# A change to a kernel

A Trainium2 kernel in raw Bass. Each change is traced through the code before it is run; then its result is given, and at the end why.

## The inputs

From the reference program:

~~~python
D_MODEL = 1024
BATCH = 1
SEQ = 1024
DEPTH = 1
N_META = 16
HEAD_DIM = 64
ATTN_HEADS = 8
ATTN_WIDTH = ATTN_HEADS * HEAD_DIM
CONV_WIDTH = D_MODEL - ATTN_WIDTH
CONV_GROUPS = CONV_WIDTH // HEAD_DIM
CONV_K = 3
BLOCK_Q = 128
N_EXPERT_GROUPS = 4
EXPERTS_PER_GROUP = 8
N_EXPERTS = N_EXPERT_GROUPS * EXPERTS_PER_GROUP
TOP_K = 2
D_EXPERT = 512
EXPERT_BLOCK = 128
EPS = 1e-6
MASK_VALUE = -1e30
SPLIT_SIZES = (ATTN_WIDTH, ATTN_WIDTH, ATTN_WIDTH, ATTN_HEADS, CONV_WIDTH, CONV_WIDTH, CONV_WIDTH)
PROJ_COLS = sum(SPLIT_SIZES)
SPLIT_POINTS = tuple(int(p) for p in np.cumsum(SPLIT_SIZES)[:-1])
kernel_name = "hymba_fox_shortconv_hiermoe_block"
_drawn_inputs = setup_inputs
def setup_inputs(seed: int = 0) -> dict:
    key = jax.random.key(seed)
    ks = jax.random.split(key, 20)
    def nrm(k, shape, scale):
        return jax.random.normal(k, shape, jnp.float32) * scale
    return {
        "x": nrm(ks[0], (BATCH, SEQ, D_MODEL), 1.0),
        "meta_tokens": nrm(ks[1], (N_META, D_MODEL), 1.0),
        "norm_mix_g": 1.0 + nrm(ks[2], (DEPTH, D_MODEL), 0.02),
        "w_in": nrm(ks[3], (DEPTH, D_MODEL, PROJ_COLS), D_MODEL ** -0.5),
        "b_forget": jax.random.uniform(ks[4], (DEPTH, ATTN_HEADS), jnp.float32, 1.0, 5.0),
        "q_norm_g": 1.0 + nrm(ks[5], (DEPTH, HEAD_DIM), 0.02),
        "k_norm_g": 1.0 + nrm(ks[6], (DEPTH, HEAD_DIM), 0.02),
        "conv_w": nrm(ks[7], (DEPTH, CONV_K, CONV_WIDTH), CONV_K ** -0.5),
        "attn_out_g": 1.0 + nrm(ks[8], (DEPTH, ATTN_WIDTH), 0.02),
        "conv_out_g": 1.0 + nrm(ks[9], (DEPTH, CONV_WIDTH), 0.02),
        "w_out": nrm(ks[10], (DEPTH, D_MODEL, D_MODEL), D_MODEL ** -0.5),
        "norm_ffn_g": 1.0 + nrm(ks[11], (DEPTH, D_MODEL), 0.02),
        "w_router_group": nrm(ks[12], (DEPTH, D_MODEL, N_EXPERT_GROUPS), D_MODEL ** -0.5),
        "b_router_group": nrm(ks[13], (DEPTH, N_EXPERT_GROUPS), 0.01),
        "w_router_expert": nrm(ks[14], (DEPTH, D_MODEL, N_EXPERTS), D_MODEL ** -0.5),
        "b_router_expert": nrm(ks[15], (DEPTH, N_EXPERTS), 0.01),
        "w_gate": nrm(ks[16], (DEPTH, N_EXPERTS, D_MODEL, D_EXPERT), D_MODEL ** -0.5),
        "w_up": nrm(ks[17], (DEPTH, N_EXPERTS, D_MODEL, D_EXPERT), D_MODEL ** -0.5),
        "w_down": nrm(ks[18], (DEPTH, N_EXPERTS, D_EXPERT, D_MODEL), D_EXPERT ** -0.5),
    }
def setup_inputs(seed=0):
    import zlib
    import numpy as np
    out = dict(_drawn_inputs(seed))
    spreads = {}
    factors = {'q_norm_g': 3.452,
     'k_norm_g': 3.147,
     'attn_out_g': 3.227,
     'conv_out_g': 3.105,
     'norm_ffn_g': 2.898,
     'b_router_group': 6.689,
     'b_router_expert': 5.342}
    for name, (base, spread) in spreads.items():
        noise = np.random.default_rng([zlib.crc32(name.encode()), seed]).standard_normal(out[name].shape)
        drawn = base * np.exp(spread * noise) if base else spread * noise
        out[name] = __import__('jax').numpy.asarray(drawn.astype(out[name].dtype))
    for name, factor in factors.items():
        out[name] = (out[name] * factor).astype(out[name].dtype)
    return out
~~~

## The kernel

This version passes the check below. Parts that the changes do not touch are left out, as marked.

~~~python
import concourse.bass as bass
from concourse import mybir
from contextlib import ExitStack
F32 = mybir.dt.float32
BF16 = mybir.dt.bfloat16
I32 = mybir.dt.int32
U32 = mybir.dt.uint32
F32R = mybir.dt.float32r
ALU = mybir.AluOpType
ACT = mybir.ActivationFunctionType
AX = mybir.AxisListType
P = 128
D = 1024
KT = D // P
# ... lines 15 to 21 left out
CW = D - AW
CT = CW // P
# ... lines 24 to 27 left out
NE = 32
# ... lines 29 to 39 left out
WC = 8 + NE
# ... lines 41 to 52 left out
    def __init__(self, nc, at, end):
        self.nc, self.at, self.end = nc, at, end
    def __call__(self, name, shape, dt=F32):
        n = 1
        for s in shape[1:]:
            n *= s
        size = n * (2 if dt == BF16 else 4)
        t = self.nc.alloc_sbuf_tensor_at(name, list(shape), dt, offset=self.at)
        self.at += -(-size // 32) * 32
        assert self.at <= self.end, (name, self.at, self.end)
        return t
def first_step(r):
    return PAIRS * r + PAIRS + 2
PE_EXTRA = {(0, "a"): "N", (0, "d"): "M", (1, "c"): "W0", (1, "d"): "W1", (2, "c"): "U0", (2, "d"): "U1",
# ... lines 67 to 77 stand in the diff
R7, R6 = NT - 1, NT - 2
# ... lines 79 to 87 stand in the diff
XJOBS.insert(XJOBS.index(("N", META_STEP // PAIRS - 1)) + 1, ("MS", NT - 1))
TAIL_FROM = len(XJOBS)
XJOBS += PE_TAIL + [("PLACE", 0)]
XTURN = {job: n for n, job in enumerate(XJOBS)}
def x_bank(job):
    if job == ("G", R6):
        return 2
    n = XTURN[job] - TAIL_FROM - (XTURN[job] > XTURN[("G", R6)])
    return 5 if n > 0 and n % 2 else 7
def x_before(job):
    return max([n + 1 for n in range(XTURN[job]) if x_bank(XJOBS[n]) == x_bank(job)], default=0)
def ring_jobs():
    jobs = [("T", NT)] + [("T", t) for t in range(NT)]
    for c in range(CT):
# ... lines 102 to 134 left out
def build(nc, x, meta, g_mix, w_in, b_forget, gq, gk, conv_w, g_attn, g_conv, w_out, g_ffn,
          w_rg, b_rg, w_re, b_re, w_gate, w_up, w_down, out):
    ctx = ExitStack()
    with ctx:
        def sem(name):
            return ctx.enter_context(nc.semaphore(name))
        top = BASE + 212864
        small = Plan(nc, BASE, BASE + 24000)
        ident = small("ident", [P, P])
        maskf = small("maskf", [P, P])
        tri = small("tri", [P, P])
        tris = small("tris", [P, P])
        ones = small("ones", [P, P])
        blockones = small("blockones", [P, P])
        iota128 = small("iota128", [P, P])
        ones64 = small("ones64", [P, P], F32R)
        selr = small("selr", [H, CT, P], F32R)
# ... lines 152 to 159 stand in the diff
        bf_b = small("bf_b", [P, H])
        gqk_b = small("gqk_b", [P, 2, HD])
        br_b = small("br_b", [P, WC])
        stat = small("stat", [P, 2, H])
        ms = small("ms", [P, 4])
        negmax = small("negmax", [P, 2, 2])
        rowsum = small("rowsum", [P, 2, H])
        iotag = small("iotag", [P, NE])
        lgt = small("lgt", [P, WC])
        top8 = small("top8", [P, 2, 8])
        top8i = small("top8i", [P, 2, 8], U32)
        gsel = small("gsel", [P, 1])
        expid = small("expid", [P, 2, NT])
# ... lines 173 to 195 left out
        A0 = small.at
        p = Plan(nc, A0, top)
# ... lines 198 to 201 left out
        p.at = x_at + 4 * KT * AW
# ... lines 203 to 206 left out
        raw_b = Plan(nc, v_at, p.at)("raw_b", [P, KT, 3 * P])
        qT_at = p.at
        qT = p("qT", [P, PAIRS, T])
        ck_low = p("ck_low", [P, H // 2, KEYS])
        kT = p("kT", [P, PAIRS, KEYS])
        ck_high = p("ck_high", [P, H // 2, KEYS])
        p.at = qT_at + 66560
        kn_at = p.at
        c_ = Plan(nc, qT_at, kn_at)
        xin = c_("xin", [P, NT + 1, D])
        hn = c_("hn", [P, 2, D])
        sqj = c_("sqj", [P, D])
        part_end = c_.at
# ... lines 220 to 226 stand in the diff
        rsb = c_("rsb", [P, T])
        c_ = Plan(nc, qT_at, part_end)
        conv_parts = [[c_(f"w_{n}_{s}", [P, KT, 3 * P], F32R) for n in ("high", "low")] for s in range(2)]
        k_size, k_hole = 4 * KT * AW // 2, 4 * KT * 3 * P
        wk_low_0 = [Plan(nc, at, kn_at)(f"wk_low_0_{n}", [P, KT // 2, AW // 2], F32R)
                    for n, at in enumerate((qT_at + k_size, qT_at + 28672))]
        wk_high_0 = Plan(nc, qT_at + 20480, kn_at)("wk_high_0", [P, KT, AW // 2], F32R)
        k_parts = [[wk_high_0, wk_low_0],
                   [Plan(nc, qT_at + k_hole * m, kn_at)(f"wk_{n}_1", [P, KT, AW // 2], F32R)
                    for m, n in enumerate(("high", "low"))]]
        c_ = Plan(nc, conv_at, v_at)
        v_parts = [c_(f"wv_{n}", [P, KT, VC], F32R) for n in ("high", "low")]
        c_ = Plan(nc, x_at, conv_at)
# ... lines 240 to 254 left out
        u2sq = y_("u2sq", [P, D])
        raw_at = m_.at
        raw_c = m_("raw_c", [P, KT, VC])
        raw_z = Plan(nc, raw_at, top)("raw_z", [P, CT, D // 2])
        conv_h = Plan(nc, x_at, conv_at)("conv_h", [P, CT, T], F32R)
        conv_l = Plan(nc, part_end, kn_at)("conv_l", [P, CT, T], F32R)
        z_parts = [[Plan(nc, qT_at + 4 * KT * 3 * P * (2 * s + m), kn_at)(f"wz_{n}_{s}", [P, CT, D // 2], F32R)
                    for m, n in enumerate(("high", "low"))] for s in range(2)]
        zx = Plan(nc, conv_at, v_at)("zx", [P, NT, D // 2])
        Z0, K0, Q0, VB = CT + 1, CT + 3, CT + 5, CT + 6
        head_chunk = {("K", 0): K0, ("K", 1): K0 + 1, ("Q", 0): Q0, ("Q", 1): VB + 1}
        n_chunks = CT + 8
        chunk_raw = [(raw_a, raw_b)[u % 2] for u in range(CT + 1)] + [raw_z] * 2 + [raw_c] * 5
        chunk_parts = ([conv_parts[u % 2] for u in range(CT + 1)] + [z_parts[1], z_parts[0]] +
                       k_parts + [q_parts, v_parts, q_parts])
        tab = Plan(nc, conv_at - 8 * TABW, conv_at)("tab", [P, 2 * TABW], I32)
        lists_at = conv_at - 8 * TABW - 4 * 64
        o_ = Plan(nc, lists_at, conv_at)
        scol = o_("scol", [1, COLS], I32)
        a_ = Plan(nc, A0, conv_at)
# ... lines 275 to 282 stand in the diff
        probs = a_("probs", [P, 2, 2, KEYS])
        metas = a_("metas", [P, H, META])
        metamin = a_("metamin", [P, H])
        pT_odd = a_("pT_odd", [P, 2 * (NT + 1) * P])
        lgc = a_("lgc", [WC, P])
        row_codes = a_("row_codes", [P, NT])
        first_code = a_("first_code", [P, 2, FIXED])
        first_sum = a_("first_sum", [P, FIXED])
        first_rows = a_("first_rows", [P, FIXED], I32)
        assert a_.at <= lists_at
        ckT = Plan(nc, conv_at, v_at)("ckT", [H, KEYS])
        b_ = Plan(nc, conv_at, v_at)
        pT = [b_("pT_even", [P, 2 * (NT + 1) * P]), pT_odd]
        aT = Plan(nc, b_.at, v_at)("aT", [P, CT, P])
# ... lines 297 to 299 left out
        oc = Plan(nc, conv_at, v_at - 4 * 2 * D)
# ... lines 301 to 323 left out
        wd = w_("wd", [P, 2, FT, D])
# ... lines 325 to 328 left out
        f_ = Plan(nc, A0, lists_at)
# ... lines 330 to 339 left out
        e_ = Plan(nc, v_at - 4 * (2 * 2 * D), v_at)
        yb = e_("yb", [P, 2, D])
        xg = e_("xg", [P, 2, D])
        l_ = Plan(nc, v_at, top)
        h1t = l_("h1t", [P, NT, D])
        y0 = l_("y0", [P, NT, D])
        y1 = l_("y1", [P, NT, D])
        ps = ctx.enter_context(nc.psum_tensor("ps", [P, 8, 512], F32))
        OB = 6
        big = ps[:, :, :].rearrange("p b n -> p (b n)")
        def buf(job, width, rows=P):
# ... lines 351 to 354 left out
        dram_u2 = nc.dram_tensor("u2_rows", [2 * T, D], F32).ap()
        dram_part = nc.dram_tensor("conv_part_rows", [T, D], F32).ap()
        dram_ck = nc.dram_tensor("minus_cum_gates", [H * KEYS], F32).ap()
        dram_h1 = nc.dram_tensor("h1_rows", [T, D], F32).ap()
        ys = nc.dram_tensor("expert_rows", [2 * T, D], F32).ap()
# ... lines 360 to 393 left out
        heads_turned = sem("heads_turned")
        heads_out = sem("heads_out")
        x_made = sem("x_bank_made")
        x_used = sem("x_bank_used")
        ck_turned = sem("minus_cum_turned")
        ck_out = sem("minus_cum_out")
        ck_in = [sem("ck_low_in"), sem("ck_high_in")]
        ck_masked = [sem("ck_low_masked"), sem("ck_high_masked")]
        ck_back = [sem(f"ck_back_{c}") for c in range(PAIRS)]
        scores_made = sem("scores_made")
        first_meta = sem("meta_scores_of_even_heads")
        scores_taken = sem("scores_taken")
        probs_ready = sem("probs_ready")
        pt_made = sem("pt_made")
        pt_out = [sem("pt_out_even"), sem("pt_out_odd")]
        pv_done = sem("pv_done")
        o_taken = sem("o_taken")
# ... lines 411 to 418 stand in the diff
        wo_ready = sem("wo_ready")
        wo_in = sem("wo_in")
        wo_first_in = sem("wo_first_in")
        xr_in = sem("xr_in")
        u2rs_ready = sem("u2rs_ready")
        u2_ready = sem("u2_ready")
        rows_out = sem("u2_rows_out")
        h1_out = sem("h1_rows_out")
        route_ready = sem("route_ready")
        gate_ask = sem("gate_ask")
        both_ready = sem("both_ready")
        slot_ready = sem("slot_ready")
        slots_clear = sem("slot_table_clear")
# ... lines 432 to 466 left out
        def wait_x_made(eng, job):
            eng.wait_ge(x_made, XTURN[job] + 1)
        def wait_x_used(eng, job):
            eng.wait_ge(x_used, XTURN[job] + 1)
# ... lines 471 to 514 left out
        def _(sp):
# ... lines 516 to 520 left out
            def load_chunk(u):
# ... lines 522 to 529 left out
                elif u in (Z0, Z0 + 1):
                    sp.dma_start(raw_z[:, :, :], w_out[AW:, :].rearrange("(k p) c -> p k c", p=P)[
                        :, :, D // 2 * (u - Z0):D // 2 * (u - Z0 + 1)]).then_inc(win_in[u], 16)
# ... lines 533 to 565 left out
            for e in range(2):
                sp.dma_start(wg[:, e, :, :], w_gate[e].rearrange("(p k) f -> p k f", p=P)).then_inc(wg_in[e], 16)
                sp.dma_start(wu[:, e, :, :], w_up[e].rearrange("(p k) f -> p k f", p=P)).then_inc(wu_in[e], 16)
                if e:
                    wait_x_made(sp, ("L", NT - 1))
# ... lines 571 to 607 left out
        def _(pool):
# ... lines 609 to 617 left out
            for tile_, value in ((maskf, 0.0), (tri, 1.0), (tris, 1.0),
                                 (ones, 1.0), (sel, 0.0), (one_b, 1.0), (blockones, 0.0),
                                 (lf, 0.0), (fz, 0.0), (wr, 0.0), (br_b, NEG)):
# ... lines 621 to 644 left out
            pool.dma_start(wr[:, :, 0:NG], w_rg.rearrange("(k p) c -> p k c", p=P), **slow).then_inc(params, 16)
            pool.dma_start(wr[:, :, WC - NE:], w_re.rearrange("(k p) c -> p k c", p=P), **slow).then_inc(params, 16)
# ... lines 647 to 655 left out
            pool.dma_start(br_b[:, WC - NE:], b_re.partition_broadcast(P)).then_inc(params, 16)
# ... lines 657 to 660 left out
            def load_zx(part, n):
                ts, cols = slice(NT // 2 * n, NT // 2 * (n + 1)), slice(D // 2 * part, D // 2 * (part + 1))
# ... lines 663 to 666 left out
            for part in range(2):
                for t in range(NT):
                    n = t // (NT // 2)
                    wait_used(pool, ("Z", t, part))
                    pool.dma_start(dram_part[P * t:P * (t + 1), D // 2 * part:D // 2 * (part + 1)],
# ... lines 672 to 700 left out
            for i in range(NT):
                if 0 < i < NT - 1:
                    place(i - 1)
                elif i:
# ... lines 705 to 710 left out
                wait_x_used(pool, ("W1", i))
# ... lines 712 to 718 left out
            place(R6)
# ... lines 720 to 733 left out
            for s in range(2):
# ... lines 735 to 739 left out
                pool.sem_inc(yb_free, 1)
            pool.sem_inc(yb_free, 1)
# ... lines 742 to 759 left out
            def gather(b, s, n_idx):
# ... lines 761 to 763 left out
                pool.sem_inc(pool_pass, 1)
# ... lines 765 to 768 left out
            def scatter(b, s, n_idx):
# ... lines 770 to 772 left out
                pool.sem_inc(pool_pass, 1)
# ... lines 774 to 777 left out
            def free_result(s, n):
                pool.wait_ge(ys_out[s], 16 * n)
                pool.sem_inc(yb_free, 1)
# ... lines 781 to 800 left out
            pool.sem_inc(all_out, 1)
        @block.tensor
        def _(pe):
            mm = nc.tensor.matmul
# ... lines 805 to 818 left out
            def three(o, lhs, rhs, k, last=KT - 1):
                (a_high, a_low), (b_high, b_low) = lhs, rhs
                mm(o, a_high, b_high, start=(k == 0), stop=False)
                mm(o, a_high, b_low, start=False, stop=False)
                return mm(o, a_low, b_high, start=False, stop=(k == last))
# ... lines 824 to 826 left out
            def channels(kind, c):
# ... lines 828 to 831 left out
                for j in range(n_chunk):
                    for k in range(KT):
                        if kind == "C" and j == 0:
                            wait_half(c, k)
                        last = three(ps[:, 3 * side(job) + j, 0:size],
# ... lines 837 to 839 left out
            def conv_mean(c):
# ... lines 841 to 843 left out
                for j in range(2):
                    last = mm(ps[:, 3 * side(job) + j, :], blockones[:, :], ysq[:, 512 * j:512 * (j + 1)],
                              start=True, stop=True)
                done(job, last)
            def tokens(job, u):
# ... lines 849 to 851 left out
                for k in range(KT):
# ... lines 853 to 855 left out
                    last = three(ps[:, 3 * side(job), 0:n], [x_[:, k, a:a + P] for x_ in (uh, ul)],
                                 [weights(u, s, k, n) for s in range(2)], k)
                done(job, last)
            def turn_cum():
# ... lines 860 to 862 left out
                b0 = 3 * side(job)
                for t in range(NT):
                    nc.tensor.transpose(ps[0:H, b0 + t // 4, P * (t % 4):P * (t % 4 + 1)], cum[:, t, :], ident[:, :])
                done(job, nc.tensor.transpose(ps[0:H, b0 + 2, 0:META], cum[0:META, NT, :], ident[0:META, 0:META]))
# ... lines 867 to 877 left out
            def scores(u):
# ... lines 879 to 881 left out
                for b in range(first_key(i), width(i), 512):
                    n = min(width(i) - b, 512)
                    for a in range(2):
                        o = 1024 * a + b - first_key(i)
                        half_rows = slice(HD * a, HD * (a + 1))
                        last = mm(big[:, o:o + n], qT[half_rows, c, P * i:P * (i + 1)],
# ... lines 888 to 901 left out
            def times_v(u, part, parts):
# ... lines 903 to 909 left out
                for j in range(n * part // parts, n * (part + 1) // parts):
                    r, t = (META, NT) if j == 0 else (P, j - 1)
                    for a in range(2):
                        h = 2 * c + a
                        m = a * n + j
                        last = mm(ps[HD * a:HD * (a + 1), OB, P * c:P * (c + 1)], v[0:r, t, HD * h:HD * (h + 1)],
# ... lines 916 to 918 left out
            def extra(kind, i):
                job = (kind, i)
                if x_before(job):
                    pe.wait_ge(x_used, x_before(job))
                b0 = x_bank(job)
                if kind == "N":
                    pe.wait_ge(l2_ready, i + 1)
                    last = nc.tensor.transpose(ps[0:H, b0, 0:P], l2[:, :], ident[:, :])
                elif kind == "M":
                    pe.wait_ge(asql_ready, i + 1)
                    wait_x_used(pe, ("N", i))
                    mm(ps[:, b0, :], ones64[:, :], asqh[:, :], start=True, stop=False)
                    mm(ps[:, b0, :], ones64[:, :], asql[:, :], start=False, stop=False)
                    for c in range(CT):
                        o = ps[:, b0, P * c:P * (c + 1)]
                        mm(o, selr[:, c, :], l2Th[:, :], start=False, stop=False)
                        last = mm(o, selr[:, c, :], l2Tl[:, :], start=False, stop=(c == CT - 1))
                elif kind in ("W0", "W1"):
                    j = int(kind[1])
# ... lines 938 to 944 stand in the diff
                elif kind in ("U0", "U1"):
                    pe.wait_ge(u2_ready, i + 1)
                    for m in range(KT // 2):
                        k = KT // 2 * int(kind[1]) + m
                        last = nc.tensor.transpose(ps[:, b0, P * m:P * (m + 1)], u2[:, P * k:P * (k + 1)],
                                                   ident[:, :])
# ... lines 951 to 958 stand in the diff
                elif kind == "MS":
                    for a in range(2):
                        if a:
                            pe.wait_ge(first_meta, 1)
                        half_rows = slice(HD * a, HD * (a + 1))
                        for c in range(PAIRS):
                            last = mm(ps[:, b0, META * (2 * c + a):META * (2 * c + a + 1)],
                                      qT[half_rows, c, P * i:P * (i + 1)], kT[half_rows, c, 0:META],
                                      start=True, stop=True)
                        if a == 0:
                            last.then_inc(first_meta, 1)
                elif kind == "G":
                    pe.wait_ge(both_ready, i + 1)
                    mm(ps[:, b0, 0:NE], tris[:, :], both[:, i, :], start=True, stop=False)
                    last = mm(ps[:, b0, 0:NE], ones[:, :], prev[:, i, :], start=False, stop=True)
                elif kind == "FIRST":
                    pe.wait_ge(routing_operands, i - R6 + 1)
                    for k in range(2):
                        last = mm(ps[:, b0, 0:FIXED], rank_hot[:, k, :], first_code[:, k, :],
                                  start=(k == 0), stop=(k == 1))
                elif kind == "CNT":
                    last = mm(ps[0:NE, b0, 0:1], prev[:, NT, :], ones[:, 0:1], start=True, stop=True)
                elif kind == "KIND":
                    pe.wait_ge(routing_operands, 3)
                    mm(ps[0:NE, b0, 0:3], tris[0:NE, 0:NE], kinds[:, :], start=True, stop=True)
                    last = mm(ps[0:NE, b0, 3:6], ones[0:NE, 0:NE], kinds[:, :], start=True, stop=True)
                else:
                    pe.wait_ge(routing_operands, 4)
                    for n in range(STEPS):
                        last = mm(ps[0:1, b0, 0:COLS], codes[:, n:n + 1], placehot[:, n, :],
                                  start=(n == 0), stop=(n == STEPS - 1))
                last.then_inc(x_made, 1)
            def stream(bank, n):
                for _ in range(n):
                    mm(ps[:, bank, :], ones64[:, :], ones64[:, :].unsqueeze(1).broadcast_to([P, 4, P]),
# ... lines 994 to 1012 left out
            for part in range(2):
                for t in range(NT):
                    job = ("Z", t, part)
                    start(job)
                    for k in range(CT):
                        if t == 0 and k % (CT // 2) == 0:
                            pe.wait_ge(chunk_low, 2 * (Z0 + part) + k // (CT // 2) + 1)
                        last = three(ps[:, 3 * side(job), :],
# ... lines 1021 to 1026 left out
            mm(ps[:, 3 * side(job), 0:(NT + 1) * H], tri[:, :], lf[:, :, :].rearrange("p t h -> p (t h)"),
               start=True, stop=False)
            done(job, mm(ps[:, 3 * side(job), 0:(NT + 1) * H], ones[:, :],
# ... lines 1030 to 1081 left out
            def product(m, b, nth, s, ks=range(KT)):
                o = ps[:, {"g": (2, 7)[s], "u": 3}[m], :]
                if ks[0] == 0:
                    pe.wait_ge(x_taken, b + 2)
                for k in ks:
                    if k % (KT // 2) == 0:
                        pe.wait_ge(w_low[m], 2 * nth + k // (KT // 2) + 1)
                    mm(o, xh[s][:, k, :], wh[m][:, k, :], start=(k == 0), stop=False)
                    mm(o, xh[s][:, k, :], wl[m][:, s, k, :], start=False, stop=False)
                    last = mm(o, xl[s][:, k, :], wh[m][:, k, :], start=False, stop=(k == KT - 1))
                if ks[-1] == KT - 1:
                    last.then_inc(done_with[m][s], 1)
            def product_half(b, ks):
                if ks[0] == 0:
# ... lines 1096 to 1098 left out
                for k in ks:
                    for n, m in enumerate("gu"):
                        last = mm(ps[HALF * n:HALF * (n + 1), 7, :], xa[:, k, :], raw[m][:, 1, k, :],
# ... lines 1102 to 1110 left out
            def down(b, nth, s):
                pe.wait_ge(h_taken, b + 2)
                pe.wait_ge(y_taken, b + 1)
                for n in range(2):
                    pe.wait_ge(w_low["d"], 2 * nth + n + 1)
                    for k in range(FT // 2 * n, FT // 2 * (n + 1)):
                        for j in range(2):
                            o, r = ps[:, 5 + j, :], 2 * k + j
                            mm(o, hh[:, k, :], wh["d"][:, r, :], start=(k == 0), stop=False)
                            mm(o, hh[:, k, :], wl["d"][:, s, r, :], start=False, stop=False)
                            last = mm(o, hl[:, k, :], wh["d"][:, r, :], start=False, stop=(k == FT - 1))
                last.then_inc(done_with["d"][s], 1)
            def down_half(b):
# ... lines 1124 to 1126 left out
                for k in range(FT):
                    for j in range(2):
                        last = mm(ps[HALF * j:HALF * (j + 1), 5 + j, :], ha[:, k, :], wd[:, 1, k, 512 * j:512 * (j + 1)],
# ... lines 1130 to 1174 left out
        def _(act):
# ... lines 1176 to 1185 left out
            def high_chunk(u):
# ... lines 1187 to 1189 left out
                elif u == 1:
                    wait_used(act, ("T", NT - 1))
                elif u == VB:
                    act.wait_ge(ck_out, 16)
                elif u >= K0:
# ... lines 1195 to 1197 left out
                for n in range(2):
                    A(chunk_half(chunk_parts[u][0], u, n), chunk_half(chunk_raw[u], u, n),
                      ACT.Copy).then_inc(chunk_high, 1)
            def high_u(t):
# ... lines 1202 to 1204 left out
                A(uh[:, :, a:b], buf(job, KT * P).rearrange("p (k n) -> p k n", k=KT)[:, :, 0:r],
                  ACT.Copy).then_inc(uh_ready, 1)
            act.wait_ge(consts, 1)
            for n, t in enumerate(toks):
                r = rows(t)
                act.wait_ge(x_in[n], 16)
                if n >= 2:
                    act.wait_ge(hn_ready, n - 1)
                then(A(sqj[0:r, :], xin[0:r, n, :], ACT.Square, accum_out=ms[0:r, n % 2:n % 2 + 1]))
                inv_root(ms[0:r, n % 2:n % 2 + 1], ms[0:r, n % 2:n % 2 + 1], 1.0 / D).then_inc(rs_ready, 1)
                if n:
                    high_u(toks[n - 1])
            high_u(toks[-1])
            high_chunk(0)
            high_chunk(1)
            act.wait_ge(consts, 2)
# ... lines 1221 to 1227 stand in the diff
                if c:
                    act.wait_ge(conv_done, c)
                count[0] += 1
                A(rsb[:, :], buf(("R", c), T), ACT.Ln, bias=eps_b[:, :]).then_inc(used[side(("R", c))], 1)
                wait_used(act, ("R", c))
                count[0] -= 1
                A(rsb[:, :], rsb[:, :], ACT.Exp, scale=-0.5).then_inc(rsb_ready, 1)
            for c in range(CT):
                job = ("C", c)
                wait_made(act, job)
                if c:
                    wait_used(act, ("H", c - 1))
                b0 = 3 * side(job)
                A(csb[:, :].rearrange("p (j n) -> p j n", j=3), ps[:, b0:b0 + 3, 0:(T + 2) // 3],
                  ACT.Copy).then_inc(used[side(job)], 1)
# ... lines 1243 to 1248 left out
            for n, t in enumerate(toks):
                job, r = ("V", t, 1), rows(t)
                wait_made(act, job)
                b0 = 3 * side(job)
                A(v[0:r, t, VC:], ps[0:r, b0, 0:AW - VC], ACT.Copy)
                A(fz[0:r, t, :], ps[0:r, b0, AW - VC:AW - VC + H], ACT.Copy).then_inc(used[side(job)], 1)
                if n == 1:
                    conv_root(CT - 1)
                if n == 3:
# ... lines 1258 to 1260 left out
                    for c in range(CT):
                        A(conv_h[:, c, :], conv[:, c, :], ACT.Copy).then_inc(conv_h_ready, 1)
# ... lines 1263 to 1267 left out
            def copy_values(t):
                job, r = ("V", t, 0), rows(t)
                wait_made(act, job)
                A(v[0:r, t, 0:VC], ps[0:r, 3 * side(job), 0:VC], ACT.Copy).then_inc(used[side(job)], 1)
            def copy_heads(n):
# ... lines 1273 to 1277 left out
                own = slice(HH // 2 * part, HH // 2 * (part + 1))
                dst = kT[:, own, slice(*u_cols(t))] if kind == "K" else qT[:, own, P * t:P * (t + 1)]
                A(dst, turned_heads(n).rearrange("p (h n) -> p h n", h=HH // 2)[:, :, 0:r],
                  ACT.Copy).then_inc(heads_out, 1)
            for n, job in enumerate(qk):
# ... lines 1283 to 1291 left out
                if n == CT_AT:
# ... lines 1293 to 1297 left out
                    b0 = 3 * side(job)
                    A(ckT[:, META:].rearrange("p (b n) -> p b n", b=2), ps[0:H, b0:b0 + 2, :], ACT.Copy,
                      scale=-1.0).then_inc(ck_turned, 1)
                    A(ckT[:, 0:META], ps[0:H, b0 + 2, 0:META], ACT.Copy, scale=-1.0).then_inc(ck_turned, 1)
                    act.wait_ge(ck_turned, 2)
                    act.sem_inc(used[side(job)], 1)
# ... lines 1304 to 1311 left out
            def evict(u, g):
# ... lines 1313 to 1317 left out
                A(pT[u % 2][:, P * at:P * (at + n)], turn_buf(g, n), ACT.Copy).then_inc(pt_out[0], 1)
# ... lines 1319 to 1324 left out
            def extra(kind, i):
                if kind == "ASQ":
# ... lines 1327 to 1330 left out
                    A(asqh[:, :], asq[:, :], ACT.Copy).then_inc(asqh_ready, 1)
                elif kind == "ARS":
# ... lines 1333 to 1336 left out
                    A(rsa[:, :], ps[:, x_bank(job), :], ACT.Ln).then_inc(x_used, 1)
                    wait_x_used(act, job)
                    A(rsa[:, :], rsa[:, :], ACT.Exp, scale=-0.5).then_inc(rsa_ready, 1)
                elif kind == "AH":
                    act.wait_ge(aT_ready, i + 1)
                    if i:
                        wait_x_made(act, ("W1", i - 1))
                    A(aTh[:, :, :], aT[:, :, :], ACT.Copy).then_inc(aTh_ready, 1)
                elif kind == "URS":
                    wait_x_used(act, ("W1", i))
                    then(A(u2sq[:, :], h1b[:, :], ACT.Square, accum_out=ms[:, 2:3]))
                    inv_root(ms[:, 2:3], ms[:, 2:3], 1.0 / D).then_inc(u2rs_ready, 1)
                elif kind == "GE":
                    act.wait_ge(gate_ask, i + 1)
                    A(gex[:, :], lgt[:, 0:NG], ACT.Exp, bias=ngm[:, 0:1], accum_out=gsum[:, :])
                    A(gratio[:, :], top8[:, 1, 1:2], ACT.Exp, bias=ngm[:, 1:2]).then_inc(gate_exp, 1)
                else:
                    job = (kind, i)
                    wait_x_made(act, job)
# ... lines 1356 to 1363 stand in the diff
            for u in range(UNITS + 2):
                n = len(turns(u - 1)) if 1 <= u <= UNITS else 0
                extras(u, "a")
                if n:
                    evict(u - 1, 0)
                extras(u, "b")
                if u < UNITS:
                    exponentials(u, 0)
                if n > 2:
                    evict(u - 1, 2)
                extras(u, "c")
                if u < UNITS:
                    exponentials(u, 1)
                for g in range(4, n, 2):
                    evict(u - 1, g)
                if 2 <= u < 2 + CT:
                    act.wait_ge(wo_ready, u - 1)
                    A(woh[:, u - 2, :], wo[:, u - 2, :], ACT.Copy).then_inc(woh_ready, 1)
                extras(u, "d")
            def high(m, b, s, after):
# ... lines 1384 to 1387 left out
                for n in range(2):
                    A(flat_half(wh[m][:, :, :], n), flat_half(raw_kf(m, s), n), ACT.Copy).then_inc(w_high[m], 1)
            for kind, i in ACT_TAIL:
                if kind == "GH":
# ... lines 1392 to 1395 left out
            extra("GE", NT - 1)
            nc.scalar.sem_inc(done_with["d"][1], 1)
            nc.scalar.sem_inc(hid_turned, 1)
            nc.scalar.sem_inc(x_taken, 1)
            nc.scalar.sem_inc(h_taken, 1)
            def high_x(b, s):
                act.wait_ge(x_turned, b + 1)
                A(xh[s][:, :, :].rearrange("p k n -> p (k n)"), big[:, 0:D], ACT.Copy).then_inc(xh_ready, 1)
            def take_x(b):
                act.wait_ge(x_turned, b + 1)
                A(xa[:, :, :].rearrange("p k (a c) -> p (k a) c", a=DEAL),
                  big[:, 0:D].rearrange("p (k a c) -> p (k a) c", k=KT, a=DEAL)[:, :, 0:HALF // DEAL],
                  ACT.Copy).then_inc(x_taken, 1)
# ... lines 1409 to 1416 left out
            def high_hidden(b):
                act.wait_ge(hid_turned, b + 2)
                A(hh[:, :, :].rearrange("p k n -> p (k n)"), ps[:, 4, :], ACT.Copy).then_inc(hh_ready, 1)
            def take_hidden(b):
                act.wait_ge(hid_turned, b + 2)
                A(ha[:, :, :], ps[:, 4, :].rearrange("p (k n) -> p k n", k=FT)[:, :, HALF:],
                  ACT.Copy).then_inc(h_taken, 1)
            def take_y(n_done, n_free, s):
                act.wait_ge(done_with["d"][s], n_done + counted["d"][s])
                act.wait_ge(yb_free, n_free)
                A(yb[:, s, :], big[:, 5 * 512:7 * 512], ACT.Copy).then_inc(y_taken, 1)
            def take_y_half(b):
                act.wait_ge(done_with["d"][1], b // 2 + 1 + counted["d"][1])
                act.wait_ge(yb_free, b + 2)
                then(A(yb[0:HALF, 1, 0:512], ps[0:HALF, 5, :], ACT.Copy))
                A(yb[0:HALF, 1, 512:], ps[HALF:, 6, :], ACT.Copy).then_inc(y_taken, 1)
# ... lines 1433 to 1480 left out
        def _(dve):
# ... lines 1482 to 1489 left out
            def low_chunk(u):
                for n in range(2):
                    dve.wait_ge(chunk_high, 2 * u + n + 1)
                    V.tensor_tensor(chunk_half(chunk_parts[u][1], u, n), chunk_half(chunk_raw[u], u, n),
                                    chunk_half(chunk_parts[u][0], u, n).bitcast(F32),
                                    ALU.subtract).then_inc(chunk_low, 1)
            def low_u(t, n):
# ... lines 1497 to 1499 left out
                V.tensor_tensor(ul[:, :, a:b], buf(job, KT * P).rearrange("p (k n) -> p k n", k=KT)[:, :, 0:r],
                                uh[:, :, a:b].bitcast(F32), ALU.subtract).then_inc(used[side(job)], 1)
            dve.wait_ge(gmix_in, 16)
            for n, t in enumerate(toks):
                r = rows(t)
                dve.wait_ge(rs_ready, n + 1)
                if n >= 2:
                    wait_made(dve, ("T", toks[n - 2]))
                V.scalar_tensor_tensor(hn[0:r, n % 2, :], xin[0:r, n, :], ms[0:r, n % 2:n % 2 + 1],
                                       gmix_b[0:r, :], ALU.mult, ALU.mult).then_inc(hn_ready, 1)
                if n:
                    low_u(toks[n - 1], n - 1)
            low_u(toks[-1], NT)
            low_chunk(0)
# ... lines 1514 to 1521 stand in the diff
                dve.wait_ge(rsb_ready, c + 1)
                V.scalar_tensor_tensor(conv[:, c, :], conv[:, c, :], gconvT[:, c:c + 1], rsb[:, :],
                                       ALU.mult, ALU.mult).then_inc(conv_done, 1)
            for c in range(CT):
                job = ("H", c)
                wait_made(dve, job)
                wait_used(dve, ("C", c))
                b0 = 3 * side(job)
                V.tensor_tensor(uc[:, :].rearrange("p (j n) -> p j n", j=3), ps[:, b0:b0 + 3, 0:(T + 2) // 3],
                                csb[:, :].rearrange("p (j n) -> p j n", j=3), ALU.mult).then_inc(used[side(job)], 1)
                wait_used(dve, job)
                y = conv[:, c, :]
                then(V.tensor_scalar(y, uc[:, 0:T], convwT[:, 0, c:c + 1], None, ALU.mult))
# ... lines 1535 to 1543 left out
            for c in range(CT):
                dve.wait_ge(conv_h_ready, c + 1)
                V.tensor_tensor(conv_l[:, c, :], conv[:, c, :], conv_h[:, c, :].bitcast(F32),
                                ALU.subtract).then_inc(conv_l_ready, 1)
# ... lines 1548 to 1554 left out
            for r, a, b in ((P, 0, NT), (META, NT, NT + 1)):
                ins = V.scalar_tensor_tensor(lf[0:r, a:b, :], fz[0:r, a:b, :], 0.0, fe[0:r, a:b, :],
                                             ALU.min, ALU.subtract)
# ... lines 1558 to 1579 left out
            for n, job in enumerate(qk):
# ... lines 1581 to 1598 left out
                else:
                    dve.sem_inc(kn_ready, 1)
                if n in next_chunk:
                    low_chunk(next_chunk[n])
            def extra(kind, i):
# ... lines 1604 to 1609 left out
                elif kind == "O":
# ... lines 1611 to 1614 left out
                elif kind == "N":
                    job = ("N", i)
                    wait_x_made(dve, job)
                    then(V.tensor_copy(l2Th[:, :], ps[0:H, x_bank(job), 0:P]))
                    V.tensor_tensor(l2Tl[:, :], ps[0:H, x_bank(job), 0:P], l2Th[:, :].bitcast(F32),
                                    ALU.subtract).then_inc(x_used, 1)
                    dve.wait_ge(asqh_ready, i + 1)
                    V.tensor_tensor(asql[:, :], asq[:, :], asqh[:, :].bitcast(F32),
                                    ALU.subtract).then_inc(asql_ready, 1)
                elif kind == "A":
                    dve.wait_ge(rsa_ready, i + 1)
                    if i:
                        wait_x_made(dve, ("W1", i - 1))
                    V.tensor_tensor(aT[:, :, :].rearrange("p k n -> p (k n)"), ot[:, :], rsa[:, :],
                                    ALU.mult).then_inc(aT_ready, 1)
                elif kind == "AL":
                    dve.wait_ge(aTh_ready, i + 1)
                    V.tensor_tensor(aTl[:, :, :], aT[:, :, :], aTh[:, :, :].bitcast(F32),
                                    ALU.subtract).then_inc(aTl_ready, 1)
                elif kind in ("W0", "W1"):
                    job = (kind, i)
                    wait_x_made(dve, job)
                    dve.wait_ge(xr_in, 16 * (i + 1))
                    own = h1b[:, 512 * int(kind[1]):512 * (int(kind[1]) + 1)]
                    V.tensor_tensor(own, ps[:, x_bank(job), :], own, ALU.add).then_inc(x_used, 1)
                elif kind == "U2":
                    dve.wait_ge(u2rs_ready, i + 1)
                    if i:
                        dve.wait_ge(rows_out, 32 * i)
# ... lines 1644 to 1657 stand in the diff
                    if i:
                        wait_x_made(dve, ("LT", i - 1))
                    V.tensor_copy(lgc[:, :], ps[0:WC, x_bank(job), 0:P]).then_inc(x_used, 1)
                elif kind == "LT":
                    job = ("LT", i)
                    wait_x_made(dve, job)
                    if i:
                        dve.wait_ge(gate_exp, i)
                    V.tensor_tensor(lgt[:, :], ps[:, x_bank(job), 0:WC], br_b[:, :], ALU.add).then_inc(x_used, 1)
                elif kind == "RT":
                    wait_x_used(dve, ("LT", i))
                    then(V.max(top8[:, 0, :], lgt[:, 0:8]))
                    then(V.max_index(top8i[:, 0, :], top8[:, 0, :], lgt[:, 0:8]))
                    then(V.tensor_copy(gsel[:, :], top8i[:, 0, 0:1]))
                    then(V.tensor_scalar(rk2[:, 0, :], iotag[:, :], gsel[:, :], NEG, ALU.not_equal, ALU.mult))
                    then(V.tensor_tensor(rk2[:, 1, :], lgt[:, WC - NE:], rk2[:, 0, :], ALU.add))
# ... lines 1674 to 1681 left out
                elif kind == "MS":
                    job = ("MS", i)
                    wait_x_made(dve, job)
                    for n in range(2):
                        hs = slice(H // 2 * n, H // 2 * (n + 1))
                        mine = V.scalar_tensor_tensor(metas[:, hs, :],
                                                      ps[:, x_bank(job), 0:H * META].rearrange(
                                                          "p (h m) -> p h m", h=H)[:, hs, :],
                                                      -1.0, (ck_low, ck_high)[n][:, :, 0:META], ALU.mult, ALU.subtract)
                        if n == 0:
                            then(mine)
                        else:
                            mine.then_inc(x_used, 1)
                    wait_x_used(dve, job)
                    then(V.tensor_reduce(metamin[:, :], metas[:, :, :], AX.X, ALU.min))
                elif kind == "G":
                    job = ("G", i)
                    wait_x_made(dve, job)
                    V.tensor_tensor(rk2[:, :, :], one[:, :, :],
                                    ps[:, x_bank(job), 0:NE].unsqueeze(1).broadcast_to([P, 2, NE]),
                                    ALU.mult).then_inc(x_used, 1)
                    wait_x_used(dve, job)
                    then(V.tensor_reduce(rank[:, :], rk2[:, :, :], AX.X, ALU.add))
                elif kind == "CODE":
# ... lines 1706 to 1708 left out
                elif kind == "HOT":
                    if i == R6:
# ... lines 1711 to 1715 left out
                elif kind == "FIRST":
                    job = ("FIRST", i)
                    if i == R6:
# ... lines 1719 to 1722 left out
                    if i == R6:
                        V.tensor_tensor(first_sum[:, :], ps[:, x_bank(job), 0:FIXED], first_sum[:, :],
                                        ALU.add).then_inc(x_used, 1)
                    else:
                        V.tensor_tensor(idxg[:, :], ps[:, x_bank(job), 0:FIXED], first_sum[:, :],
                                        ALU.add).then_inc(idx_ready, 2)
                        dve.wait_ge(idx_ready, 2)
                        dve.sem_inc(x_used, 1)
                    wait_x_used(dve, job)
                elif kind == "S":
# ... lines 1733 to 1770 left out
            for u in range(UNITS + 2):
# ... lines 1772 to 1787 left out
                if 3 <= u < 3 + CT:
                    dve.wait_ge(woh_ready, u - 2)
                    V.tensor_tensor(wol[:, u - 3, :], wo[:, u - 3, :], woh[:, u - 3, :].bitcast(F32),
                                    ALU.subtract).then_inc(wol_ready, 1)
                if 2 <= u < 2 + CT:
# ... lines 1793 to 1795 left out
                    elif k == 1:
# ... lines 1797 to 1800 left out
            def rest(m, s, n):
                return V.tensor_tensor(flat_half(wl[m][:, s, :, :], n), flat_half(raw_kf(m, s), n),
                                       flat_half(wh[m][:, :, :], n).bitcast(F32), ALU.subtract).then_inc(w_low[m], 1)
# ... lines 1804 to 1809 left out
            def low_x(b, nth, s):
                dve.wait_ge(xh_ready, nth + 1)
                V.tensor_tensor(xl[s][:, :, :].rearrange("p k n -> p (k n)"), big[:, 0:D],
                                xh[s][:, :, :].rearrange("p k n -> p (k n)").bitcast(F32),
                                ALU.subtract).then_inc(x_taken, 1)
            dve.wait_ge(codes_ready, 6)
            wait_x_made(dve, ("FIRST", R6))
            extra("CODE", R7)
            then(V.tensor_scalar(free_expert[:, :], expert[:, :], float(FIXED), None, ALU.is_ge))
            extra("G", R7)
            extra("HOT", R7)
            job = ("CNT", 0)
            wait_x_made(dve, job)
            V.tensor_copy(cnt[:, :], ps[0:NE, x_bank(job), 0:1]).then_inc(x_used, 1)
            wait_x_used(dve, job)
            extra("FIRST", R7)
# ... lines 1826 to 1829 left out
            V.tensor_tensor(small_one, free_expert[:, :], big_one, ALU.subtract).then_inc(routing_operands, 1)
            extra("S", R7)
# ... lines 1832 to 1835 left out
            V.tensor_copy(sums[:, :], ps[0:NE, x_bank(job), 0:6]).then_inc(x_used, 1)
# ... lines 1837 to 1841 left out
            then(V.tensor_scalar(plans[:, 5:6], big_sum, in_pairs, 0.0, ALU.subtract, ALU.max))
            then(V.tensor_scalar(plans[:, 6:7], sums[:, 4:5], in_pairs, 0.0, ALU.subtract, ALU.max))
# ... lines 1844 to 1852 left out
            extra("GT", R7)
# ... lines 1854 to 1864 left out
            then(V.tensor_scalar(place_m[:, :], place_m[:, :], in_pairs, float(FIXED), ALU.subtract, ALU.add))
# ... lines 1866 to 1877 left out
            V.tensor_scalar(rowf[:, :], ps[0:1, x_bank(job), 0:COLS], float(TABC), None, ALU.add).then_inc(x_used, 1)
# ... lines 1879 to 1902 left out
            def low_hidden(b, nth):
                dve.wait_ge(hh_ready, nth + 1)
                V.tensor_tensor(hl[:, :, :].rearrange("p k n -> p (k n)"), ps[:, 4, :],
                                hh[:, :, :].rearrange("p k n -> p (k n)").bitcast(F32),
                                ALU.subtract).then_inc(h_taken, 1)
# ... lines 1908 to 1949 left out
def kernel(**inputs):
# ... lines 1951 to 1962 left out
    args.append(nc.dram_tensor("out_0", (T, D), F32, kind="ExternalOutput").ap())
    build(nc, *args)
    r = _run(nc, [arrays], core_ids=[0])
    return r.results[0]["out_0"].reshape(1, T, D)
~~~

## The check

Each version is built for the chip and then run in the instruction-level simulator with its race detector on. The run must end, and the outputs must be finite and agree with the reference within bounds. A version can fail by a data race, a semaphore race, a deadlock, NaN or inf, wrong values, a read of memory that it has not written, or a refusal by the build. The simulator fills memory that was never written with NaN and refuses most reads of bytes that still belong to an earlier tile.

## Change 1, to the kernel above

~~~diff
--- before.py
+++ after.py
@@ -67,11 +67,10 @@
             (3, "c"): "L", (3, "d"): "LT", (5, "b"): "G"}
 META_STEP = UNITS - PAIRS - 2
 DVE_EXTRA = {(-1, "d"): "SQ", (0, "a"): "O", (0, "b"): "N", (1, "a"): "A", (1, "b"): "AL", (1, "d"): "W0",
-             (2, "a"): "W1", (2, "b"): "U2", (2, "d"): "U0", (3, "a"): "U1", (3, "d"): "L", (4, "a"): "LT",
+             (2, "a"): "W1", (2, "b"): "U2", (3, "a"): "U1", (3, "d"): "L", (4, "a"): "LT",
              (4, "d"): "RT", (5, "c"): "G", (6, "c"): "GT"}
 FOLLOWS = {"G": "S"}
-ACT_EXTRA = {(0, "b"): "ASQ", (1, "a"): "ARS", (1, "b"): "AH", (2, "a"): "URS", (2, "d"): "U0", (3, "a"): "U1",
-             (5, "d"): "GE"}
+ACT_EXTRA = {(0, "b"): "ASQ", (1, "a"): "ARS", (1, "b"): "AH", (2, "a"): "URS", (2, "d"): "U0", (5, "d"): "GE"}
 def extras_at(table, step, place):
     return [(kind, r) for r in reversed(range(NT)) for (rel, at), kind in table.items()
             if at == place and step == first_step(r) + rel and step < UNITS + 2]
@@ -79,9 +78,9 @@
 PE_TAIL = [("N", R7), ("M", R7), ("W0", R7), ("G", R6), ("W1", R7), ("FIRST", R6), ("U0", R7), ("U1", R7), ("L", R7),
            ("LT", R7), ("G", R7), ("CNT", 0), ("FIRST", R7), ("KIND", 0)]
 DVE_TAIL = [("O", R7), ("LT", R6), ("N", R7), ("A", R7), ("AL", R7), ("RT", R6), ("GL", 0), ("GL", 1), ("W0", R7),
-            ("G", R6), ("W1", R7), ("HOT", R6), ("U2", R7), ("FIRST", R6), ("S", R6), ("GT", R6), ("U0", R7), ("U1", R7),
+            ("G", R6), ("W1", R7), ("HOT", R6), ("U2", R7), ("FIRST", R6), ("S", R6), ("GT", R6), ("U1", R7),
             ("L", R7), ("LT", R7), ("RT", R7)]
-ACT_TAIL = [("ASQ", R7), ("ARS", R7), ("AH", R7), ("GH", 0), ("GE", R6), ("URS", R7), ("U0", R7), ("U1", R7)]
+ACT_TAIL = [("ASQ", R7), ("ARS", R7), ("AH", R7), ("GH", 0), ("GE", R6), ("URS", R7), ("U0", R7)]
 STREAMED = {("N", R7): 4, ("M", R7): 7, ("W0", R7): 13, ("U0", R7): 12, ("L", R7): 4, ("LT", R7): 2, ("G", R7): 10,
             ("FIRST", R7): 3, ("KIND", 0): 6}
 XJOBS = [job for u in range(UNITS + 2) for place in "abcd" for job in extras_at(PE_EXTRA, u, place)]
@@ -152,8 +151,7 @@
         l2 = small("l2", [P, H])
         l2Th = small("l2Th", [H, P], F32R)
         l2Tl = small("l2Tl", [H, P], F32R)
-        wrh = small("wrh", [P, KT, WC], F32R)
-        wrl = small("wrl", [P, KT, WC], F32R)
+        wr = small("wr", [P, KT, WC])
         gattnT = small("gattnT", [P, CT])
         gconvT = small("gconvT", [P, CT])
         convwT = small("convwT", [P, 3, CT])
@@ -220,7 +218,6 @@
         gmix_b = Plan(nc, c_.at, kn_at)("gmix_b", [P, D])
         csb = c_("csb", [P, T + 2])
         early = Plan(nc, c_.at, kn_at)
-        wr = early("wr", [P, KT, WC])
         sel = early("sel", [H, CT, P])
         uc = c_("uc", [P, T + 2])
         ysq = c_("ysq", [P, T])
@@ -275,8 +272,8 @@
         wo = Plan(nc, A0, conv_at)("wo", [P, CT, D])
         h1b = a_("h1b", [P, D])
         u2 = a_("u2", [P, D])
-        u2Th = a_("u2Th", [P, KT, P], F32R)
-        u2Tl = a_("u2Tl", [P, KT, P], F32R)
+        u2T = a_("u2T", [P, KT, P])
+        a_.at = A0 + 4 * CT * D
         gffn_b = a_("gffn_b", [P, D])
         woh = a_("woh", [P, CT, D], F32R)
         wol = a_("wol", [P, CT, D], F32R)
@@ -411,8 +408,6 @@
         asqh_ready = sem("asqh_ready")
         asql_ready = sem("asql_ready")
         exact_ready = sem("exact_ready")
-        wrl_ready = sem("wrl_ready")
-        u2Th_ready = sem("u2Th_ready")
         l2_ready = sem("l2_ready")
         rsa_ready = sem("rsa_ready")
         aT_ready = sem("aT_ready")
@@ -938,7 +933,6 @@
                     pe.wait_ge(aTl_ready, i + 1)
                     if i == 0:
                         pe.wait_ge(wol_ready, CT)
-                        pe.wait_ge(wrl_ready, 1)
                     for k in range(CT):
                         last = three(ps[:, b0, :], [a[:, k, :] for a in (aTh, aTl)],
                                      [w[:, k, 512 * j:512 * (j + 1)] for w in (woh, wol)], k, CT - 1)
@@ -951,8 +945,7 @@
                 elif kind == "L":
                     wait_x_used(pe, ("U1", i))
                     for k in range(KT):
-                        last = three(ps[0:WC, b0, 0:P], [w[:, k, :] for w in (wrh, wrl)],
-                                     [u[:, k, :] for u in (u2Th, u2Tl)], k)
+                        last = mm(ps[0:WC, b0, 0:P], wr[:, k, :], u2T[:, k, :], start=(k == 0), stop=(k == KT - 1))
                 elif kind == "LT":
                     wait_x_used(pe, ("L", i))
                     last = nc.tensor.transpose(ps[:, b0, 0:WC], lgc[:, :], ident[0:WC, 0:WC])
@@ -1221,7 +1214,6 @@
             act.wait_ge(params, 16 * NPAR)
             A(ones64[:, :], blockones[:, :], ACT.Copy).then_inc(exact_ready, 1)
             A(selr[:, :, :], sel[:, :, :], ACT.Copy).then_inc(exact_ready, 1)
-            A(wrh[:, :, :], wr[:, :, :], ACT.Copy).then_inc(exact_ready, 1)
             act.wait_ge(consts, 2)
             def conv_root(c):
                 wait_made(act, ("R", c))
@@ -1356,8 +1348,8 @@
                     if i:
                         wait_x_made(act, ("L", i - 1))
                     ks = slice(KT // 2 * int(kind[1]), KT // 2 * (int(kind[1]) + 1))
-                    A(u2Th[:, ks, :].rearrange("p k n -> p (k n)"), ps[:, x_bank(job), :],
-                      ACT.Copy).then_inc(u2Th_ready, 1)
+                    A(u2T[:, ks, :].rearrange("p k n -> p (k n)"), ps[:, x_bank(job), :],
+                      ACT.Copy).then_inc(x_used, 1)
             def extras(u, place):
                 for kind, i in extras_at(ACT_EXTRA, u, place):
                     extra(kind, i)
@@ -1514,8 +1506,7 @@
             low_chunk(1)
             dve.wait_ge(consts, 2)
             dve.wait_ge(params, 16 * NPAR)
-            dve.wait_ge(exact_ready, 3)
-            V.tensor_tensor(wrl[:, :, :], wr[:, :, :], wrh[:, :, :].bitcast(F32), ALU.subtract).then_inc(wrl_ready, 1)
+            dve.wait_ge(exact_ready, 2)
             then(V.tensor_scalar(gqk_b[:, 0, :], gqk_b[:, 0, :], HD ** -0.5, None, ALU.mult))
             then(V.tensor_tensor(gqk_b[:, 0, :], gqk_b[:, 0, :], gqk_b[:, 1, :], ALU.mult))
             def conv_norm(c):
@@ -1644,14 +1635,14 @@
                         wait_x_made(dve, ("U1", i - 1))
                     V.scalar_tensor_tensor(u2[:, :], h1b[:, :], ms[:, 2:3], gffn_b[:, :], ALU.mult,
                                            ALU.mult).then_inc(u2_ready, 1)
-                elif kind in ("U0", "U1"):
+                elif kind == "U1":
                     job = (kind, i)
-                    j = int(kind[1])
-                    dve.wait_ge(u2Th_ready, 2 * i + j + 1)
-                    ks = slice(KT // 2 * j, KT // 2 * (j + 1))
-                    V.tensor_tensor(u2Tl[:, ks, :].rearrange("p k n -> p (k n)"), ps[:, x_bank(job), :],
-                                    u2Th[:, ks, :].rearrange("p k n -> p (k n)").bitcast(F32),
-                                    ALU.subtract).then_inc(x_used, 1)
+                    wait_x_made(dve, job)
+                    wait_x_used(dve, ("U0", i))
+                    if i:
+                        wait_x_made(dve, ("L", i - 1))
+                    V.tensor_copy(u2T[:, KT // 2:, :].rearrange("p k n -> p (k n)"),
+                                  ps[:, x_bank(job), :]).then_inc(x_used, 1)
                 elif kind == "L":
                     job = ("L", i)
                     wait_x_made(dve, job)
~~~

### Trace

1. The diff, in order.
   - DVE_EXTRA loses "U0", and ACT_EXTRA loses "U1".
   - DVE_TAIL loses ("U0", R7), and ACT_TAIL loses ("U1", R7).
   - `wrh` and `wrl` become one F32 `wr` in `small`; the early `wr` goes.
   - `u2Th` and `u2Tl` become F32 `u2T`, and `a_.at` is set to A0 + 4*CT*D.
   - Semaphores `wrl_ready` and `u2Th_ready` go, and so does the W-job wait on `wrl_ready`.
   - The L job becomes one F32 matmul per k.
   - ACT drops the `wrh` copy (`exact_ready` reaches 2). ACT's U0 copies to `u2T` and increments `x_used`.
   - DVE waits `exact_ready` 2 and makes no `wrl`. DVE's U1 copies bank to `u2T` and increments `x_used`.

2. Space. `wr` is 8*40*4 = 1280 bytes and replaces two such tiles in `small`, so that plan shrinks. With CT = 4, A0 + 4*CT*D is A0 + 16384. `h1b`, `u2` and `u2T` take 4096 bytes each, ending at A0 + 12288, and the jump puts `gffn_b` where it was. `wo` still covers exactly the first 16384 bytes.

3. Is `wr` written before its first read? Pool memsets `wr` and then fills both column ranges, incrementing `params`. DVE passes `dve.wait_ge(params, 16 * NPAR)` before any `wol`. PE passes `pe.wait_ge(wol_ready, CT)` in W0 of row 0, well before L of row 0. That chain replaces `wrl_ready`. Since `wr` has left the area of `uc` and `ysq`, later conv writes cannot damage it.

4. `exact_ready`: two increments remain, for `ones64` and `selr`, and the printed wait asks for 2. Other waits on it, if any, are in left-out lines. The early `sel` is read before the second increment, and DVE reaches the conv work after that wait, so `uc` may cover it.

5. Operands. F32 by F32 with output `ps[0:WC, b0, 0:P]` is 40 partitions by 128 columns in one bank, with start at k = 0 and stop at k = 7. Both operands are F32, as in the `tris`/`both` matmul. ACT and DVE both read PSUM and write F32 SBUF, which is legal. Precision is not lower than with the three split products.

6. `u2T` hazards. ACT's U0 writes k 0..3 after `wait_x_made(act, ("L", i - 1))`; DVE's U1 writes k 4..7 after the same wait. L waits `x_used` for U1. DVE's U1 increments only after `wait_x_used(dve, ("U0", i))`, so, if counts stand for jobs, both halves have landed. Row 0 writes over `wo` bytes: U0 exists only after W0, which waited `wol_ready` CT, and `wol` itself follows `woh`. That closes too.

7. What does `x_used` mean? It is one counter, and every wait asks for a turn number plus 1, so increments must come in XJOBS order. U0's increment has moved from DVE's queue to ACT's. Is the order still forced?
   Steady state first: `x_bank` gives n at or below zero for every job before TAIL_FROM, hence bank 7, and `x_before` is then the preceding turn plus 1. Row 0 runs N, M, W0, W1 at steps 6 to 7, U0 and U1 at 8, L and LT at 9. Row 3 has N, M, G of row 2, W0, W1, U0, U1, L, LT. PE makes no job until the previous one is used. ACT's U0 increment follows W1's and precedes U1's. Nothing can swap there.

8. The tail, with PE_TAIL turns relative to TAIL_FROM: N 0, M 1, W0 2, G(R6) 3, W1 4, FIRST(R6) 5, U0 6, U1 7, L 8. G(R6) has bank 2, and later jobs subtract one. N is bank 7, M 5, W0 7, W1 (n = 3) 5, FIRST (4) 7, U0 (5) 5, U1 (6) 7, L (7) 5. Let S be TAIL_FROM.
   - FIRST(R6): `x_before` is W0, count S + 3.
   - U0(R7): `x_before` is W1, count S + 5.
   - U1(R7): `x_before` is FIRST(R6), count S + 6.
   So PE may make U0 while FIRST is not yet used.

9. Can ACT increment for U0 before DVE increments for FIRST? DVE_TAIL runs ("W1", R7), ("HOT", R6), ("U2", R7), ("FIRST", R6). U2 increments `u2_ready` before DVE starts FIRST. PE's U0 needs `pe.wait_ge(u2_ready, i + 1)` and `x_used` of S + 5, both true then. PE issued FIRST earlier, but making FIRST does not mean DVE has read it. ACT's tail ends GE(R6), URS(R7), U0(R7). GE waits `gate_ask`; URS waits W1 used. U0 then waits only `wait_x_made(act, job)` and L of R6 made, copies, and does `.then_inc(x_used, 1)`. No step in that chain follows DVE's FIRST.

10. Could a hidden line close it? ACT's U0 branch is printed whole, from `job = (kind, i)` through the increment, and PE's `extra` branch for U0 is printed too. The PE loop around the tail and the ACT_TAIL loop are left out in part; the visible chain has no wait on FIRST's use. The `stream` matmuls before U0 add time only. They make DVE likely to finish FIRST earlier, which is timing and not an ordering.

11. Values: after W1, `x_used` is S + 5. Expected: DVE's FIRST brings S + 6, ACT's U0 brings S + 7. Permitted: ACT's U0 brings S + 6 first. Then PE's U1 wait for S + 6 is met by the wrong increment, and PE transposes into bank 7 while DVE may still be reading `ps[:, x_bank(job), 0:FIXED]` of FIRST there. DVE's own `wait_x_used(dve, job)` after FIRST's add could likewise be met by ACT's increment, before `first_sum` is complete.
    In the version before, DVE did FIRST and then U0 on one queue, with both increments its own; ACT's copy raised only `u2Th_ready`. The lost ordering is therefore new.

12. The new wait in DVE's U1, for S + 7, orders U1 after U0 but says nothing of FIRST against U0. It needs both increments, so it is sound by count. ARS, the other ACT increment, belongs to M: M waits N used, and W0 waits on `aTl`, which derives from `rsa_ready`, so that one stays ordered.

13. Deadlock? ACT's U0 at (2,"d") precedes DVE's U1 at (3,"a"), and neither waits on later work in its own queue. In the tail, the total of increments is unchanged: one per job. No hang follows.

14. Weighing. Space, operand rules, weights and `u2T` reuse all close. What is left is one counter raised by two engines with no order between FIRST(R6) on DVE and U0(R7) on ACT, and waits for S + 6 that either can meet. The bank 7 overlap is a consequence that needs an unlucky schedule, while the unordered increments are there on every schedule. The forecast is a semaphore race on `x_used`; a data race in bank 7 is the next likeliest report.

Verdict before the run: it fails with a semaphore race (chance of passing: 9 in 100).

### Result

The version failed with a semaphore race.

~~~text
SemaphoreRace: Activation (I-7201) increments semaphore 163:x_bank_used from 69 to 70 and is not ordered after DVE (I-9028)'s wait for it >= 69, which can be met by DVE (I-9026) (incremented it to 69) and also by this update: on hardware the wait may pass after either.
~~~

## Trying a fix

Steps 9 and 11 found this. DVE (I-9026) is FIRST(R6)'s add, raising `x_used` to 69; I-9028 is its wait. Activation (I-7201) is U0(R7)'s copy, meant for 70. The copy must follow 69; waiting on ACT before it supplies that without holding PE's transposes.

~~~diff
--- before.py
+++ after.py
@@ -1349,4 +1349,5 @@
                         wait_x_made(act, ("L", i - 1))
                     ks = slice(KT // 2 * int(kind[1]), KT // 2 * (int(kind[1]) + 1))
+                    act.wait_ge(x_used, XTURN[job])
                     A(u2T[:, ks, :].rearrange("p k n -> p (k n)"), ps[:, x_bank(job), :],
                       ACT.Copy).then_inc(x_used, 1)
~~~

ACT's increment now follows the 69 increments that DVE's wait counts, so it cannot stand in for FIRST. In earlier rows PE already waits for the preceding turn, and the line is met. DVE's printed way to FIRST(R6) needs only URS from ACT, which precedes U0, so no cycle appears. Totals and tiles are unchanged. What remains is a fault later than the reported point or in left-out lines. Chance of passing: 88 in 100.

The patched version passed the check.

The run confirms that the line removes the reported race, with nothing new found; the patched version was not run on a chip. It cures the fault: ACT's increment follows FIRST's. It gives up the overlap of ACT's U0 copy with FIRST's read. "needs only URS from ACT" is false: `N`, `A` and `AL` of R7, earlier in `DVE_TAIL`, need ASQ, ARS and AH, and `LT` of R6 needs GE of row 5. These also precede U0, so the printed lines hold no cycle; the pass shows that the left-out lines add none.

## Why change 1 failed

The message names one safe order: an increment that a wait does not count, but that can also meet it, comes after that wait. Being ordered after the increments that the wait counts is enough too, and the patch supplies that. Before the change, DVE's own queue kept both increments in turn order.

A chip could be harmed (not run): the early count also frees PE's U1 to write bank 7 while DVE reads FIRST there, which the Trainium skill's PSUM page calls a collision error.

The trace in hindsight. The forecast was right. Step 9 decided it, and step 11 then named the very wait in the message. Step 10 rested in part on the left-out PE and ACT tail loops, and the result settles that they hold no ordering wait. Step 11's other fault, the bank 7 overlap, is gone in the patched version, because ACT waits for FIRST's use before U0's increment, so PE's U1 cannot start on the wrong one.

To carry over. When an increment of a turn-counting semaphore moves to another engine, check for each wait on it that any increment the wait does not count is ordered after the wait or after the increments that it counts, above all in a tail where jobs alternate between banks and wait only for the last user of their own bank.
